# Forward pass of an SSD, gated MLP and HGRN trunk

A Trainium2 kernel in Tile, and a series of changes to it. Each change is traced through the code, then its result is given.

The kernel runs one token block of 512 through an SSD layer, a gated MLP, an HGRN layer and a second MLP, each phase with its own pool of temporaries. The projections that go through `mm3` split each fp32 operand into a high and a low part and add three TensorE products into one PSUM bank; `unit` loads a weight piece through `raws` and splits it into `whip` and `wlop`. In the HGRN phase `hcore` handles two heads per call and yields costs, and after each yield `fill` advances the generator `bg`, whose jobs `qf`, `vg` and `out0` trace one `mm3` per trip at 0.65. Program order is fixed for TensorE inside `tc.manual_schedule`; elsewhere the scheduler orders ready work by its dependencies, and a tile's slot passes on once all its accesses are done.

## The inputs

The reference program's inputs, by name, type and shape:

~~~text
x: float32 [1, 512, 1024]
p: float32 [2, 1, 512, 256]
ssd_w_in: float32 [1, 1024, 5152]
ssd_conv_w: float32 [1, 4, 3072]
ssd_conv_b: float32 [1, 3072]
ssd_dt_bias: float32 [1, 32]
ssd_a_log: float32 [1, 32]
ssd_d: float32 [1, 32]
ssd_norm_w: float32 [1, 2048]
ssd_w_out: float32 [1, 2048, 1024]
hgrn_w_in: float32 [1, 1024, 4096]
hgrn_lower_bounds: float32 [1, 1024]
hgrn_norm_w: float32 [1, 128]
hgrn_w_out: float32 [1, 1024, 1024]
ln_g: float32 [2, 2, 1024]
ln_b: float32 [2, 2, 1024]
mlp_w1: float32 [2, 1024, 4096]
mlp_w2: float32 [2, 4096, 1024]
ple_w_proj: float32 [2, 256, 1024]
ple_w_gate: float32 [2, 1024, 1024]
~~~

## The kernel

This version passes the check below. Parts that the changes do not touch are left out, as marked.

~~~python
from contextlib import ExitStack
import numpy as np
import concourse.bass as bass
from concourse import mybir
from concourse._compat import with_exitstack
F32 = mybir.dt.float32
F32R = mybir.dt.float32r
U8 = mybir.dt.uint8
AF = mybir.ActivationFunctionType
ALU = mybir.AluOpType
PSUM = bass.MemoryType.PSUM
P = 128
T = 512
NCH = 4
D = 1024
DI = 2048
NG = 4
FF = 4096
PLE = 256
ALPHA = 4.0 ** 0.25
EPS = 1e-5
LEAD = 100
RAWS = 3
FIRST = 1000
SOON = 40
EARLY = 60
PERIODS = ("TTTTTTTT",) + 3 * ("TTQTQTQTQTQTQTQ",) + ("QQQQQQQ",)
SUMS = (60, 300, 300, 300)
JOBS = "q2 q3 q4 q5 v2 q6 q7 v3 o".split()
FILL = (2.94, 1.15, 1.35, 1.95, 2.22)
VALUE_SUMS = 60
STEPS = (2.0, 2.0, 1.4, 1.33)
AHEAD = 6.0
LAST = 0.78
CONSTS = dict(ident=P, triu=P, eps=1, convw=96, convb=24, dskip=16, snw=16, dtc=2, hlb=8, hnw=1)
@with_exitstack
def trunk(ctx: ExitStack, tc, a):
    nc = tc.nc
    pool = lambda name, bufs, **kw: ctx.enter_context(tc.tile_pool(name=name, bufs=bufs, **kw))
    cpool = pool("consts", 1)
    raws = pool("raws", RAWS)
    whip = pool("whip", 6)
    wlop = pool("wlop", 6)
    b8 = pool("b8", 9)
    accp = pool("accp", 1)
    w4 = pool("w4", 2)
# ... lines 47 to 53 left out
    def nm(s):
        uid[0] += 1
        return f"{s}_{uid[0]}"
    def mk(p, shape, tag, dt=F32, **kw):
        return p.tile(list(shape), dt, tag=tag, name=nm(tag), **kw)
    def f32(t):
        return t.bitcast(F32)
    two = dict(xs=2, sz=2, cv=2, cm=2, cbm=2)
    mlp = dict(r=8, blk=2, sg=2)
    bufs = dict(ssd=dict(two, ss=2), mlp0=mlp, hgrn=dict(two, xs=4, sz=4, cv=4, y=2, pv=2, btok=2, sc=2, scb=2, qd=2), mlp1=mlp)
    phase = []
    def begin(name):
        if phase:
            phase[1].__exit__(None, None, None)
            phase.clear()
        phase.append(tc.tile_pool(name=name, bufs=1, reuse_waits="tile"))
        phase.append(phase[0].__enter__())
        phase.reverse()
        phase.append(bufs[name])
    def tmp(tag, shape, dt=F32):
        return mk(phase[0], shape, tag, dt, bufs=phase[2].get(tag, 1))
    def bank(p, tag):
        return mk(p, [P, T], tag)
    def bc(ap, axis, n):
        v = ap.unsqueeze(axis)
        shape = list(v.shape)
        shape[axis] = n
        return v.to_broadcast(shape)
    def unit(src, lead=LEAD):
        n = src.shape[1]
        with tc.high_priority(offset=lead):
            raw = mk(raws, [P, 1024], "raw")
            nc.sync.dma_start(raw[:, :n], src)
        return split(raw[:, :n], lead)
    def split(f, lead=LEAD):
        n = f.shape[1]
        with tc.high_priority(offset=lead):
            hi = mk(whip, [P, 1024], "whi", F32R)
            nc.scalar.copy(hi[:, :n], f)
            lo = mk(wlop, [P, 1024], "wlo", F32R)
            nc.vector.tensor_sub(lo[:, :n], f, f32(hi[:, :n]))
        return hi, lo
    def mm3(out, sh, sl, mh, ml, start, stop, **kw):
        nc.tensor.matmul(out, sh, mh, start=start, stop=False, **kw)
        nc.tensor.matmul(out, sh, ml, start=False, stop=False, **kw)
        nc.tensor.matmul(out, sl, mh, start=False, stop=stop, **kw)
    class Split:
        def __init__(self, n):
            self.hi = [mk(b8, [P, 4, T], "b8", F32R) for _ in range((n + 3) // 4)]
            self.lo = [mk(b8, [P, 4, T], "b8", F32R) for _ in range((n + 3) // 4)]
        def h(self, k, sl=slice(0, T)):
            return self.hi[k // 4][:, k % 4, sl]
        def l(self, k, sl=slice(0, T)):
            return self.lo[k // 4][:, k % 4, sl]
    def project(src, xs, ps, m=P, tok=slice(0, T)):
        hi, lo = src
        for k in range(8):
            c = slice(k * m, (k + 1) * m)
            mm3(ps[:m, tok], hi[:, c], lo[:, c], xs.h(k, tok), xs.l(k, tok), k == 0, k == 7)
    nc.gpsimd.memset(mk(pad, [P, 16], "pad"), 0.0)
    begin("ssd")
    acc = mk(accp, [P, NCH, D], "acc")
    with tc.high_priority(offset=FIRST):
        idle = tmp("sq", [P, T])
        nc.vector.memset(idle, 0.0)
# ... lines 119 to 122 left out
    four = [(mk(whip, [P, 2, T], "whi", F32R), mk(wlop, [P, 2, T], "wlo", F32R)) for _ in range(4)]
    with tc.high_priority(offset=FIRST):
        slots = [acc[:, k, :].rearrange("p (a t) -> p a t", a=2) for k in range(4)]
        slots += [mk(w4, [P, 2, T], "ab"[k % 2]) for k in range(4)]
        for k in range(8):
            nc.sync.dma_start(slots[k], a["xw"][k])
            if k == 3:
                dtw = mk(raws, [P, 1024], "raw")
                nc.sync.dma_start(dtw[:, :256], a["wdt"])
        for k in range(8):
            hi, lo = (v[:, k % 2, :] for v in four[k // 2])
            (nc.scalar.copy if k else nc.vector.tensor_copy)(x_s.h(k), slots[k][:, 0, :])
            nc.vector.tensor_sub(x_s.l(k), slots[k][:, 0, :], f32(x_s.h(k)))
            for i in range(0, T, T if k else 256):
                cs = slice(i, i + (T if k else 256))
                nc.scalar.copy(hi[:, cs], slots[k][:, 1, cs])
                nc.vector.tensor_sub(lo[:, cs], slots[k][:, 1, cs], f32(hi[:, cs]))
    cst = mk(cpool, [P, sum(CONSTS.values())], "cst")
    nc.sync.dma_start(cst, a["cst"])
    cols, at = {}, 0
    for name, n in CONSTS.items():
# ... lines 144 to 155 left out
    def ln_params(i):
        g = mk(w4, [P, D], "a")
        b = mk(w4, [P, D], "b")
        nc.sync.dma_start(g, a["ln"][2 * i : 2 * i + 1, :].to_broadcast([P, D]))
        nc.sync.dma_start(b, a["ln"][2 * i + 1 : 2 * i + 2, :].to_broadcast([P, D]))
        return g, b
    def layer_norm(i, c, gb, sums=None):
# ... lines 163 to 165 left out
        if sums is None:
# ... lines 167 to 169 left out
            nc.vector.bn_aggr(mv, st.rearrange("p a b -> p (a b)"))
            nc.scalar.activation(sd, mv[:, 1:2], AF.Sqrt, bias=eps)
        else:
            nc.vector.tensor_scalar(mv[:, 0:1], sums[:, c, 0:1], sums[:, c, 1:2], -1.0 / D, ALU.add, ALU.mult)
            sq = mk(sm, [P, 2], "lnsq")
            for h in range(2):
                nc.scalar.activation(
                    tmp("cbm" if i == 2 else "sg", [P, T]), src[:, h * 512 : (h + 1) * 512], AF.Square, bias=mv[:, 0:1], accum_out=sq[:, h : h + 1]
                )
            nc.vector.tensor_add(mv[:, 1:2], sq[:, 0:1], sq[:, 1:2])
            nc.scalar.activation(sd, mv[:, 1:2], AF.Sqrt, scale=1.0 / D, bias=eps)
        rs = mk(sm, [P, 1], "lnrs")
        nc.vector.reciprocal(rs, sd)
# ... lines 183 to 185 left out
    def transpose_split(src, dst, c):
        sl = slice(c * P, (c + 1) * P)
        for q in range(2):
# ... lines 189 to 192 left out
            v = pt.rearrange("p (j t) -> p j t", j=4)
            h = dst.hi[q][:, :, sl]
            with tc.high_priority(offset=SOON):
                nc.scalar.copy(h, v)
                nc.vector.tensor_sub(dst.lo[q][:, :, sl], v, f32(h))
            yield
    def out_part(units, n, xs, c, h, first, scale, last=False, sums=None):
        sl = slice(c * P, (c + 1) * P)
        ps = bank(psj, "pj")
        for k in range(n):
            hi, lo = units[k // 2]
            ks = slice((k % 2) * 512, (k % 2 + 1) * 512)
            mm3(ps, xs.h(k, sl), xs.l(k, sl), hi[:, ks], lo[:, ks], k == 0, k == n - 1)
        d = acc[:, c, h * 512 : (h + 1) * 512]
        with tc.high_priority(offset=SOON if last else 0):
            if scale is not None:
                nc.vector.scalar_tensor_tensor(d, ps, scale[:, c : c + 1], d, ALU.mult, ALU.add)
            elif first:
                nc.vector.scalar_tensor_tensor(d, d, ALPHA, ps, ALU.mult, ALU.add)
            elif sums is not None:
                nc.vector.tensor_tensor_reduce(d, ps, d, 1.0, 0.0, ALU.add, ALU.add, sums[:, c, h : h + 1])
            else:
                nc.vector.tensor_add(d, ps, d)
    def out_project(w, xs, first, after=None, turned=None, sums=None, scale=None):
        if after is not None:
            units = [unit(w[i]) for i in range(4)]
            for c in range(NCH):
                for h in range(2):
                    out_part(units[2 * h : 2 * h + 2], 4, xs, c, h, first, scale, True, sums)
                after(c)
                for _ in turned(c):
                    pass
        else:
            for h in range(2):
                units = [unit(w[2 * h + i]) for i in range(2)]
                for c in range(NCH):
                    out_part(units, 4, xs, c, h, first, scale)
    def norm(i):
        gb = ln_params(i)
        h_s = Split(8)
        sums = mk(sm, [P, NCH, 2], "lnsum") if i else None
        def chunk(c):
            with tc.high_priority(offset=SOON if c < 2 or i % 2 == 0 else 0):
                layer_norm(i, c, gb, sums)
        return h_s, chunk, lambda c: transpose_split(acc[:, c, :], h_s, c), sums
# ... lines 238 to 240 left out
        def put(name, f):
            hi, lo = blk[name][:, 0, ks, :], blk[name][:, 1, ks, :]
            nc.scalar.copy(hi, f)
            nc.vector.tensor_sub(lo, f, f32(hi))
# ... lines 245 to 257 left out
        def load(i, u, src):
            t[i][u] = tmp("r", [P, 1024])
            nc.sync.dma_start(t[i][u], src)
# ... lines 261 to 368 left out
        def turn(h, c):
            sl = slice(c * P, (c + 1) * P)
            pt = bank(pst, "pt")
            for j in range(4):
                nc.tensor.transpose(pt[:, j * P : (j + 1) * P], acc[:, c, h * 512 + j * P : h * 512 + (j + 1) * P], ident)
            v = pt.rearrange("p (j t) -> p j t", j=4)
            hh = x_n.hi[h][:, :, sl]
            nc.scalar.copy(hh, v)
            nc.scalar.copy(rows[c // 2][:, h, :, c % 2 * P : (c % 2 + 1) * P], v)
            nc.vector.tensor_sub(x_n.lo[h][:, :, sl], v, f32(hh))
        pps = {}
        def proj(c, pu, chunk=None, cs=slice(0, T)):
            ps = pps[c] = bank(*((psj, "pj") if c > 1 and pps else (psy, "py%d" % (c % 2))))
            sl = slice(c * P, (c + 1) * P) if chunk is None else slice(chunk * P, (chunk + 1) * P)
            for k in range(2):
                ks = slice(k * 512 + cs.start, k * 512 + cs.stop)
                mm3(ps[:, cs], p_s[0][:, k, sl], p_s[1][:, k, sl], pu[0][:, ks], pu[1][:, ks], k == 0, k == 1)
# ... lines 386 to 430 left out
        def put(f):
            t = mk(b8, [P, 2, 4, 256], "b8", F32R)
            nc.scalar.copy(t[:, 0], f)
            nc.vector.tensor_sub(t[:, 1], f, f32(t[:, 0]))
            return lambda k, c: tuple(t[:, i, k, c * P : (c + 1) * P] for i in range(2))
        def part(i, j):
            sl = lambda c: slice((2 * i + c) * P, (2 * i + c + 1) * P)
            return lambda k, c: (xs.h(4 * j + k, sl(c)), xs.l(4 * j + k, sl(c)))
        def product(x, us, banks, start, drain):
            for c in range(2):
                for k in range(4):
                    hi, lo = us[k // 2]
                    ks = slice(k % 2 * T, (k % 2 + 1) * T)
                    mm3(banks[c], *x(k, c), hi[:, ks], lo[:, ks], start and k == 0, k == 3, skip_group_check=True)
                with tc.high_priority(offset=SOON):
                    drain(c, banks[c])
        def first(i, j):
            return lambda c, ps: nc.scalar.copy(res[j][i][:, c], ps)
        def more(i, j):
            return lambda c, ps: nc.vector.tensor_add(res[j][i][:, c], ps, res[j][i][:, c])
# ... lines 451 to 528 left out
    def dt_tail():
        pt = bank(pst, "pt")
        for i, src in enumerate((dt, cs, wt)):
            nc.tensor.transpose(pt[:, i * P : (i + 1) * P], src, ident)
        t = mk(cpool, [P, 3, NCH, 32], "toks")
        nc.vector.tensor_copy(t, pt[:, : 3 * P].rearrange("p (i c h) -> p i c h", i=3, c=NCH))
        return t[:, 0], t[:, 2], t[:, 1]
    def conv_silu(ps, i, out):
        cv = tmp("cv", [P, T])
        nc.scalar.activation(cv, ps, AF.Identity, scale=convw[:, i, 3:4], bias=convb[:, i : i + 1])
        for k in range(3):
            d = 3 - k
            nc.vector.scalar_tensor_tensor(cv[:, d:], ps[:, : T - d], convw[:, i, k : k + 1], cv[:, d:], ALU.mult, ALU.add)
        nc.scalar.activation(out, cv, AF.Silu)
    wssd = a["wssd"]
    def projected(i):
        if i < 4:
            return first[i]
        ps = bank(psj, "pj")
        project(unit(wssd[i - 4]), x_s, ps)
        return ps
    def bc_group(g):
        bcm = []
        for which in range(2):
            ps = projected(10 * g + which)
            t = tmp(("bm", "cm")[which], [P, T])
            conv_silu(ps, 16 + 4 * which + g, t)
            bcm.append(t)
        return bcm
    def bc_prep(bcm):
# ... lines 559 to 562 left out
        btok = tmp("btok", [P, 3, P])
        nc.scalar.copy(btok, pt[:, : 3 * P].rearrange("p (c n) -> p c n", c=3))
        pc = bank(psy, "py0")
        for c in range(NCH):
            sl = slice(c * P, (c + 1) * P)
            nc.tensor.matmul(pc[:, sl], bm[:, sl], cm[:, sl], start=True, stop=True)
        cbm = tmp("cbm", [P, T])
        nc.vector.tensor_mul(
            cbm.rearrange("p (c l) -> p c l", c=NCH), pc.rearrange("p (c l) -> p c l", c=NCH), bc(triu, 1, NCH)
        )
        return btok, cbm, cm
    toks = []
    def xz(j):
        ps = projected(10 * (j // 4) + 2 + 2 * (j % 4))
        xs = tmp("xs", [P, T])
        conv_silu(ps, j, xs)
        if j == 1:
            toks.extend(dt_tail())
        ps = projected(10 * (j // 4) + 3 + 2 * (j % 4))
        sz = tmp("sz", [P, T])
        nc.scalar.activation(sz, ps, AF.Silu)
        return xs, sz
    def core(j, xs, sz, y, toks, btok, cbm, cm, ss=None):
        dt_tok, w_tok, cs_tok = toks
        csb = mk(w4, [P, 2, T], "a")
        nc.sync.dma_start(csb, bass.AP(tensor=csd.tensor, offset=csd.offset + 2 * j * T, ap=[[0, P], [T, 2], [1, T]]))
        pt = bank(pst, "pt")
        for c in range(NCH):
# ... lines 591 to 596 left out
        xw = tmp("xw", [P, 3, 2, 64])
        nc.vector.tensor_mul(xw, ptv[:, 0:3], bc(w_tok[:, 0:3, hs], 3, 64))
        nc.vector.tensor_mul(xdt4, ptv, bc(dt_tok[:, :, hs], 3, 64))
        pst_ = bank(psm, "pm")
        for c in range(3):
# ... lines 602 to 609 left out
        for c in range(1, 3):
            nc.vector.tensor_mul(pv[:, c], pv[:, c - 1], bc(cd[:, :, c], 2, 64))
            nc.vector.tensor_add(pv[:, c], stv[:, c], pv[:, c])
        m = mk(w4, [P, 2, T], "b")
# ... lines 614 to 619 left out
        nc.scalar.activation(m, m, AF.Exp)
        nc.vector.tensor_mul(m, m, bc(cbm, 1, 2))
        ecs = tmp("ecs", [P, 3 * P])
        for r in range(2):
# ... lines 624 to 644 left out
        nc.vector.tensor_add(y[:, P:], y[:, P:], ecs)
        nc.vector.tensor_mul(y, y, sz)
        return ri
    def sq_sum(y, ss):
        sq = tmp("ss" if ss is None else "sq", [P, T])
        nc.scalar.activation(sq, y, AF.Square)
        if ss is None:
            return sq
        nc.vector.tensor_add(ss, ss, sq)
        return ss
    def rms_group(ss):
        pr = bank(pst, "pt")
        for c in range(NCH):
            for r in range(0, P, 64):
                nc.tensor.matmul(
                    pr[r : r + 64, 64 * c : 64 * c + 64], ss[:, c * P + r : c * P + r + 64], ones_s, start=True, stop=True
                )
        ri = mk(sm, [P, NCH], "ri")
        nc.scalar.activation(ri, pr[:, : 64 * NCH].rearrange("p (c n) -> p c n", c=NCH)[:, :, 0], AF.Sqrt, bias=eps)
        nc.vector.reciprocal(ri, ri)
        return ri
    def ssd_out(g, s, ri, *after):
        out_project(a["wso"][4 * g : 4 * g + 4], s, False, *after, scale=ri)
    pend = None
    ys = None
# ... lines 670 to 672 left out
    for j in range(17):
        nbcm = bc_group(j // 4) if j % 4 == 0 and j < 16 else None
        cur = xz(j) if j < 16 else None
        if j == 4:
            nc.sync.dma_start(acc, a["x"])
            for c in range(NCH):
                nc.vector.tensor_scalar(acc[:, c, :], acc[:, c, :], ALPHA, None, ALU.mult)
        if pend is not None:
            i = j - 1
            if i % 4 == 0:
# ... lines 683 to 685 left out
            y = tmp("y", [P, T])
            due = bool(outs) and (i % 4 == 1 or i == 15) and i != 13
            ri = core(i, *pend, y, toks, *prep, outs[0][2] if due else None)
            w = snw[:, i : i + 1]
            nc.scalar.activation(ys.h(i % 4), y, AF.Copy, scale=w)
            nc.vector.scalar_tensor_tensor(ys.l(i % 4), y, w, f32(ys.h(i % 4)), ALU.mult, ALU.subtract)
            ss = sq_sum(y, ss)
            if i % 4 == 3:
                outs.append((i // 4, ys, ss))
            if due:
                ssd_out(*outs.pop(0)[:2], ri)
        if nbcm is not None:
            bcm = nbcm
        pend = cur
    h_s, *after = norm(0)
    g, s, ss = outs.pop(0)
    ssd_out(g, s, rms_group(ss), *after)
    begin("mlp0")
    x_s, rows, late = mlp_and_gate(0, h_s, False)
    made = {}
    with tc.manual_schedule(engines={mybir.EngineType.PE}):
        values4(x_s, rows, late)
    begin("hgrn")
    lmask = mk(cpool, [P, 8, 32], "lmask", U8)
    lmf = mk(raws, [P, 1024], "raw")[:, :256].rearrange("p (m l) -> p m l", m=8)
    nc.sync.dma_start(lmf, a["lmask"])
    nc.vector.tensor_copy(lmask, lmf)
    scs = [tmp("sc", [P, NCH, P]) for _ in range(2)]
    scbs = [tmp("scb", [P, NCH, 32]) for _ in range(2)]
    for t in scs + scbs:
        nc.gpsimd.memset(t, 0.0)
    lb0 = mk(cpool, [P, 8], "lb0")
    nc.vector.tensor_sub(lb0, hlb, hlb)
    nc.scalar.activation(lb0, lb0, AF.Exp)
    lbr = mk(cpool, [P, 8], "lbr")
    nc.vector.reciprocal(lbr, lb0)
    nc.vector.tensor_mul(lb0, lb0, lbr)
    lb = mk(cpool, [P, 8], "lb")
    nc.vector.tensor_sub(lb, lb0, lb0)
    lbc = mk(cpool, [P, 8], "lbc")
    nc.vector.tensor_scalar(lbc, lb, -1.0, 1.0, ALU.mult, ALU.add)
    def vg(i):
        pss = {}
        units = []
        res = [mk(w4, [P, 2, T], "ab"[half]) for half in range(2)]
        for j, c in ((j, c) for j in range(4) for c in range(NCH)):
            if j == len(units):
                units.append(unit(a["whvg"][4 * i + j]))
            if j == 0:
                pss[c] = bank(psj, "pj")
            hi, lo = units[j]
            sl = slice(c * P, (c + 1) * P)
            for k in range(2):
                ks = slice(k * 512, (k + 1) * 512)
                x = x_s.h(2 * j + k, sl), x_s.l(2 * j + k, sl)
                mm3(pss[c], *x, hi[:, ks], lo[:, ks], j + k == 0, j == 3 and k == 1)
                yield 0.65
            if j == 3:
                nc.scalar.copy(res[c // 2][:, c % 2], pss[c])
        for r in res:
            nc.scalar.activation(r[:, :, 256:], r[:, :, 256:], AF.Silu)
        made["vg", i] = res
    def qf(h):
        ps = []
        for w in range(2):
            hi, lo = unit(a["whq"][2 * h + w])
            ps.append(bank(psj, "pj"))
            for k in range(8):
                c = slice(k * P, (k + 1) * P)
                mm3(ps[w], hi[:, c], lo[:, c], x_s.h(k), x_s.l(k), k == 0, k == 7)
                yield 0.65
            if w == 0:
                q = tmp("xs", [P, T])
                nc.scalar.copy(q, ps[0])
        f = tmp("sz", [P, T])
        nc.scalar.activation(f, ps[1], AF.Sigmoid)
        nc.scalar.activation(f, f, AF.Identity, scale=lbc[:, h : h + 1], bias=lb[:, h : h + 1])
        kk = tmp("cv", [P, T])
        nc.scalar.activation(kk, ps[1], AF.Sigmoid, scale=-1.0)
        nc.scalar.activation(kk, kk, AF.Copy, scale=lbc[:, h : h + 1])
        made["qf", h] = q, f, kk
    def out0():
        for h in range(2):
            units = [unit(a["who"][2 * h + i]) for i in range(2)]
            for c in range(NCH):
                sl = slice(c * P, (c + 1) * P)
                ps = bank(psj, "pj")
                for k in range(4):
                    hi, lo = units[k // 2]
                    ks = slice((k % 2) * 512, (k % 2 + 1) * 512)
                    mm3(ps, halves[0].h(k, sl), halves[0].l(k, sl), hi[:, ks], lo[:, ks], k == 0, k == 3)
                    yield 0.65
                d = acc[:, c, h * 512 : (h + 1) * 512]
                nc.vector.scalar_tensor_tensor(d, d, ALPHA, ps, ALU.mult, ALU.add)
    def background():
        yield from qf(0)
        yield from qf(1)
        for job in JOBS:
            yield from {"v": vg, "q": qf}[job[0]](int(job[1])) if job != "o" else out0()
    bg = background()
    credit = [0.0]
    def need(*key):
        while key not in made:
            next(bg)
        return made[key]
    def fill(n):
        credit[0] += n
        while credit[0] > 0:
            n = next(bg, None)
            if n is None:
                return
            credit[0] -= n
    def blocks32(t):
        return t.rearrange("p (b u) -> p b u", u=32)
    def enter_heads(h0):
        R = range(2)
        q, f, kk = ([need("qf", h0 + r)[n] for r in R] for n in range(3))
        near = [tmp("qd", [P, T // 32, 88]) for r in R]
        qd = [t[:, :, 32:64] for t in near]
        for r in R:
            nc.vector.tensor_mul(qd[r], blocks32(q[r]), blocks32(f[r]))
            nc.scalar.copy(near[r][:, :, :32], blocks32(q[r]))
        made["core", h0] = q, f, kk, near, qd
    def hcore(h0, s, i0):
        R = range(2)
        if h0 == 0:
            enter_heads(0)
        q, f, kk, near, qd = made.pop(("core", h0))
        py = lambda r: bank(psy, "py%d" % r)
        tokens = lambda c, b: (slice(b, b + 32), slice(c * P + b, c * P + b + 32))
        def distant(r, u):
            sv = qd[r].rearrange("p k (s f u) -> p k s f u", f=4, u=u)
            tv = tot[r].rearrange("p (k s f) -> p k s f", k=T // 32, f=4)
            v2 = near[r][:, :, 64:80].rearrange("p k (s t u) -> p k s t u", t=2, u=u)
            v3 = near[r][:, :, 80:].rearrange("p k (s u) -> p k s u", u=u)
            for t in range(2):
                nc.vector.tensor_mul(v2[:, :, :, t], sv[:, :, :, 2 + t], bc(tv[:, :, :, 1 + t], 3, u))
            nc.vector.tensor_mul(v3, v2[:, :, :, 1], bc(tv[:, :, :, 1], 3, u))
        tot = f
        tots = [tmp("y", [P, T]) for r in R]
        toff = 0
        wide = {0: 0, 2: 32}
        keep = lambda to, mask, pc: nc.vector.copy_predicated(to, bc(mask, 1, NCH), pc)
        byblock = lambda t: t.rearrange("p (c b u) -> p c b u", c=NCH, u=32)
        for m in range(5):
            half = 1 << m
            if m in wide:
                pcs = [py(r) for r in R]
                for r in R:
                    distant(r, half)
            for r in R:
                if m not in wide and m < 4:
                    continue
                n = 88 - wide[m] if m in wide else 16
                for c in range(NCH):
                    for b in range(0, P, 32):
                        bs, ts = tokens(c, b)
                        if m in wide:
                            at, qs = n * c, near[r][:, ts.start // 32, wide[m] :]
                        else:
                            at, qs = 224 + n * c, qd[r][:, ts.start + 16 : ts.stop]
                        nc.tensor.matmul(pcs[r][bs, at : at + n], kk[r][:, ts], qs, start=True, stop=True)
            nb = T // (2 * half)
            nt = []
            for r in R:
                kv = kk[r].rearrange("p (b two u) -> p b two u", two=2, u=half)
                tv = tot[r].rearrange("p (b two) -> p b two", two=2)
                nc.vector.tensor_mul(kv[:, :, 0, :], kv[:, :, 0, :], bc(tv[:, :, 1], 2, half))
                if m < 4:
                    old = qd[r].rearrange("p k (s two u) -> p k s two u", two=2, u=half)
                    new = old if m < 3 else q[r].rearrange("p (k s two u) -> p k s two u", k=T // 32, two=2, u=half)
                    ta = tot[r].rearrange("p (k s two) -> p k s two", k=T // 32, two=2)[:, :, :, 0]
                    nc.vector.tensor_mul(new[:, :, :, 1], old[:, :, :, 1], bc(ta, 3, half))
                    if m == 3:
                        nc.scalar.copy(new[:, :, :, 0], old[:, :, :, 0])
                        qd[r] = q[r]
                else:
                    qv = qd[r].rearrange("p (b two u) -> p b two u", two=2, u=half)
                    nc.vector.tensor_mul(qv[:, :, 1, :], qv[:, :, 1, :], bc(tv[:, :, 0], 2, half))
                nt.append(tots[r][:, toff : toff + nb])
                nc.vector.tensor_mul(nt[r], tv[:, :, 0], tv[:, :, 1])
            toff += nb
            tot = nt
            if m == 4:
                far = [t.rearrange("p k l -> p (k l)")[:, : 96 * NCH].rearrange("p (c d u) -> p c d u", c=NCH, u=32) for t in near]
                for r in R:
                    qv, tv = byblock(qd[r]), tot[r].rearrange("p (c b) -> p c b", c=NCH)
                    nc.vector.tensor_mul(far[r][:, :, :2], qv[:, :, 2:], bc(tv[:, :, 1:3], 3, 32))
                    nc.vector.tensor_mul(far[r][:, :, 2], far[r][:, :, 1], bc(tv[:, :, 1], 2, 32))
            for r in R:
                sc, scb, pc = scs[r], scbs[r], pcs[r]
                if m in wide:
                    n = 88 - wide[m]
                    u = half
                    pc = pc[:, : n * NCH].rearrange("p (c l) -> p c l", c=NCH)
                    if m == 0:
                        keep(scb, lmask[:, 0], pc[:, :, :32])
                    pc = pc[:, :, 32 - wide[m] :]
                    m0 = 1 + 3 * (m // 2)
                    keep(scb, lmask[:, m0], pc[:, :, :32])
                    sv = scb.rearrange("p c (s f u) -> p c s f u", f=4, u=u)
                    mv = lmask.rearrange("p m (s f u) -> p m s f u", f=4, u=u)
                    v2 = pc[:, :, 32:48].rearrange("p c (s t u) -> p c s t u", t=2, u=u)
                    for t in range(2):
                        keep(sv[:, :, :, 2 + t], mv[:, m0 + 1, :, 2 + t], v2[:, :, :, t])
                    keep(sv[:, :, :, 3], mv[:, m0 + 2, :, 3], pc[:, :, 48:].rearrange("p c (s u) -> p c s u", u=u))
                elif m == 4:
                    pc = pc[:, 224:288].rearrange("p (c l) -> p c l", c=NCH)
                    keep(scb[:, :, 16:], lmask[:, 7, 16:], pc)
                    for b in range(0, P, 32):
                        bs = slice(b, b + 32)
                        nc.scalar.copy(sc[bs, :, bs], scb[bs])
            if m not in wide:
                yield FILL[0] * STEPS[m // 2]
        row = lambda k, odd: 32 * (3 - k if odd else k)
        first = lambda k: 288 + 128 * (k == 2)
        runs = [[(0, 0), (0, 2)], [(1, 0), (1, 2), (2, 1), (2, 3)], [(2, 0), (2, 2), (1, 1), (1, 3)], [(0, 1), (0, 3)]]
        runs = [[(k, c, b) for k, c in run for b in range(k + 1, 4)] for run in runs]
        for r in R:
            qv = byblock(qd[r])
            for group in zip(*runs):
                for k, c, b in group:
                    g, at, s0 = row(k, c % 2), first(k) + 32 * ((3 - k) * (c // 2) + b - k - 1), c * P + 32 * k
                    qs = qv[:, c, b] if b == k + 1 else far[r][:, c, 2 if k == 0 and b == 3 else b - 2]
                    nc.tensor.matmul(pcs[r][g : g + 32, at : at + 32], kk[r][:, s0 : s0 + 32], qs, start=True, stop=True)
        nt = []
        for r in R:
            kv, tv = byblock(kk[r]), tot[r].rearrange("p (c b) -> p c b", c=NCH)
            wv = tots[r][:, toff : toff + 2 * NCH].rearrange("p (c b) -> p c b", c=NCH)
            nt.append(tots[r][:, toff + 2 * NCH : toff + 3 * NCH])
            nc.vector.tensor_mul(wv[:, :, 1], tv[:, :, 2], tv[:, :, 3])
            nc.vector.tensor_mul(wv[:, :, 0], tv[:, :, 1], wv[:, :, 1])
            nc.vector.tensor_mul(kv[:, :, :2], kv[:, :, :2], bc(wv, 3, 32))
            nc.vector.tensor_mul(kv[:, :, 2], kv[:, :, 2], bc(tv[:, :, 3], 2, 32))
            nc.vector.tensor_mul(nt[r], tv[:, :, 0], wv[:, :, 0])
        heads = [t.rearrange("p (c b) -> p c b", c=NCH)[:, :, 0] for t in tot]
        tot = nt
        def settle(r):
            qv = byblock(qd[r])
            nc.vector.tensor_mul(qv[:, :, 1], qv[:, :, 1], bc(heads[r], 2, 32))
            nc.vector.tensor_mul(qv[:, :, 2:], far[r][:, :, 0::2], bc(bc(heads[r], 2, 2), 3, 32))
            for k in range(3):
                for odd in range(2):
                    g, n = row(k, odd), 96 - 32 * k
                    pc = pcs[r][g : g + 32, first(k) : first(k) + 2 * n].rearrange("p (c l) -> p c l", c=2)
                    nc.scalar.copy(scs[r][32 * k : 32 * k + 32, odd::2, 32 * (k + 1) :], pc)
        yield FILL[0] * STEPS[3]
        kt = []
        for r in R:
            pt = bank(pst, "pt")
            for c in range(3):
                nc.tensor.transpose(pt[:, c * P : (c + 1) * P], kk[r][:, c * P : (c + 1) * P], ident)
            kt.append(tmp("btok", [P, 3, P]))
            nc.scalar.copy(kt[r], pt[:, : 3 * P].rearrange("p (c k) -> p c k", c=3))
            settle(1 - r)
            yield FILL[1]
        res = need("vg", h0 // 2)
        v = lambda c, r: res[c // 2][:, c % 2, r * P : (r + 1) * P]
        sg = lambda c, r: res[c // 2][:, c % 2, 256 + r * P : 256 + (r + 1) * P]
        sv = []
        for r in R:
            pss = py(1) if r else bank(psm, "pm")
            for c in range(3):
                nc.tensor.matmul(pss[:, c * P : (c + 1) * P], kt[r][:, c, :], v(c, r), start=True, stop=True)
            sv.append(tmp("pv", [P, 3, P]))
            carried = nc.scalar.copy(sv[r][:, 0], pss[:, 0:P])
            for c in range(1, 3):
                nc.vector.scalar_tensor_tensor(
                    sv[r][:, c], sv[r][:, c - 1], tot[r][:, c : c + 1], pss[:, c * P : (c + 1) * P], ALU.mult, ALU.add
                )
            yield FILL[2]
        if h0 < 6:
            for r in R:
                need("qf", h0 + 2 + r)
            with tc.issue_after(carried.ins):
                enter_heads(h0 + 2)
        os = []
        for r in R:
            po = py(r)
            for c in range(NCH):
                sl = slice(c * P, (c + 1) * P)
                nc.tensor.matmul(po[:, sl], scs[r][:, c, :], v(c, r), start=True, stop=c == 0)
                if c:
                    nc.tensor.matmul(po[:, sl], qd[r][:, sl], sv[r][:, c - 1, :], start=False, stop=True)
            ms = mk(sm, [P, NCH], "hms")
            o = tmp("cbm", [P, NCH, P])
            for c in range(NCH):
                nc.scalar.activation(o[:, c, :], po[:, c * P : (c + 1) * P], AF.Square, accum_out=ms[:, c : c + 1])
            nc.scalar.activation(ms, ms, AF.Sqrt, scale=1.0 / P, bias=eps)
            ri = mk(sm, [P, NCH], "hri")
            nc.vector.reciprocal(ri, ms)
            for c in range(NCH):
                nc.vector.scalar_tensor_tensor(
                    o[:, c, :], po[:, c * P : (c + 1) * P], ri[:, c : c + 1], sg(c, r), ALU.mult, ALU.mult
                )
            os.append(o)
            yield FILL[3]
        for r in R:
            pt = bank(pst, "pt")
            for c in range(NCH):
                nc.tensor.transpose(pt[:, c * P : (c + 1) * P], os[r][:, c, :], ident)
            nc.scalar.activation(s.h(i0 + r), pt, AF.Copy, scale=hnw[:, 0:1])
            nc.vector.scalar_tensor_tensor(s.l(i0 + r), pt, hnw[:, 0:1], f32(s.h(i0 + r)), ALU.mult, ALU.subtract)
            yield FILL[4]
    halves = []
    with tc.manual_schedule(engines={mybir.EngineType.PE}):
        for h in range(0, 8, 2):
            if h % 4 == 0:
                halves.append(Split(4))
            if h == 0:
                need("qf", 1)
                fill(AHEAD)
            scale = 1.0 if h < 6 else LAST
            for n in hcore(h, halves[-1], h % 4):
                fill(n * scale)
        for _ in bg:
            pass
    h_s, *after = norm(2)
    out_project(a["who"][4:8], halves[1], False, *after)
    begin("mlp1")
    mlp_and_gate(1, h_s, True)
    phase[1].__exit__(None, None, None)
def _levels():
    i = np.arange(P)
    out = np.zeros((P, 8, 32), np.float32)
    s, l = i[:, None] % 32, i[None, :32]
    out[:, 0, :] = s == l
    for n, u in ((1, 1), (4, 4)):
        for d in range(3):
            out[:, n + d, :] = (s // u == l // u - d - 1) & (s // (4 * u) == l // (4 * u))
    out[:, 7, :] = (s < 16) & (l >= 16)
    return out
def _tiles_m(w):
    k, m = w.shape
    return np.ascontiguousarray(w.reshape(k // P, P, m // P, P).transpose(2, 1, 0, 3)).reshape(m // P, P, k)
def _tiles_g(w):
    k = w.shape[0]
    v = w.reshape(k // 512, 2, 2, P, 2, 512).transpose(0, 4, 1, 3, 2, 5)
    return np.ascontiguousarray(v).reshape(k // 128, P, D)
def _tiles_h(w):
    k = w.shape[0]
    v = w.reshape(k // 256, 2, P, 2, 512).transpose(3, 0, 2, 1, 4)
    return np.ascontiguousarray(v).reshape(k // 128, P, D)
def _tiles_vg(wv, wg):
    v = np.stack([wv, wg]).reshape(2, 4, 2, P, 4, 256).transpose(4, 1, 3, 2, 0, 5)
    return np.ascontiguousarray(v).reshape(16, P, 1024)
def _cols(v):
    return np.ascontiguousarray(v.reshape(-1, P).T)
def _rows(v):
    return np.ascontiguousarray(v.reshape(-1, P, v.shape[1]).transpose(1, 0, 2))
def kernel(**inputs):
# ... lines 1037 to 1055 left out
    dtc = np.tile(np.stack([g["ssd_dt_bias"][0], g["ssd_a_log"][0]], axis=1), (4, 1))
# ... lines 1057 to 1069 left out
    arrays = {
# ... lines 1071 to 1074 left out
        "wso": _tiles_g(g["ssd_w_out"][0]),
        "whq": np.stack([t[h] for h in range(8) for t in (tq, tf)]),
        "whvg": _tiles_vg(hv, hg),
        "who": _tiles_g(g["hgrn_w_out"][0]),
        "cst": np.concatenate([consts[n] for n in CONSTS], axis=1),
        "lmask": _levels(),
# ... lines 1081 to 1090 left out
    for name, v in arrays.items():
        v = np.ascontiguousarray(v)
        feeds[f"in_{name}"] = v
        args[name] = nc.dram_tensor(f"in_{name}", v.shape, mybir.dt.from_np(v.dtype), kind="ExternalInput").ap()
    args["csd"] = nc.dram_tensor("csd", (32, T), F32).ap()
    args["out"] = nc.dram_tensor("out_0", (T, D), F32, kind="ExternalOutput").ap()
    with _tile.TileContext(nc) as tc:
        trunk(tc, args)
    r = _run(nc, [feeds], core_ids=[0])
    return r.results[0]["out_0"].reshape(1, T, D)
~~~

## The check

Each version is built for the chip and then run in the instruction-level simulator with its race detector on. The run must end, and the outputs must be finite and agree with the reference within bounds. A version can fail by a data race (a PSUM bank conflict among them), a semaphore race, a deadlock, NaN or inf, wrong values, a read of memory that it has not written, or a refusal by the build. The simulator fills memory that was never written with NaN and refuses most reads of bytes that still belong to an earlier tile. Tile gives a tile its slot at its first write; tiles of one tag take their slots in the order in which the code first writes them, while other ready work may be reordered; a deadlock over slots is found when the kernel is built.

## Change 1, to the kernel above

~~~diff
--- before.py
+++ after.py
@@ -804,7 +804,7 @@
         qd = [t[:, :, 32:64] for t in near]
         for r in R:
             nc.vector.tensor_mul(qd[r], blocks32(q[r]), blocks32(f[r]))
-            nc.scalar.copy(near[r][:, :, :32], blocks32(q[r]))
+            tc.keep_in_program_order(nc.scalar.copy(near[r][:, :, :32], blocks32(q[r])))
         made["core", h0] = q, f, kk, near, qd
     def hcore(h0, s, i0):
         R = range(2)
@@ -955,10 +955,7 @@
                 )
             yield FILL[2]
         if h0 < 6:
-            for r in R:
-                need("qf", h0 + 2 + r)
-            with tc.issue_after(carried.ins):
-                enter_heads(h0 + 2)
+            enter_heads(h0 + 2)
         os = []
         for r in R:
             po = py(r)
~~~

The change marks the `nc.scalar.copy` into `near` with `tc.keep_in_program_order` and calls `enter_heads(h0 + 2)` without the preceding `need` loop and `tc.issue_after`. Two things are to be checked: whether every wait of the pinned copies is met by work that does not itself wait behind them on the Scalar queue, and whether `need` inside `enter_heads` still completes both `qf` jobs before `q`, `f` and `kk` are read.

`enter_heads(h0 + 2)` is traced after both `sv` rounds and both `settle` calls. A pinned copy reads `q[r]`, written by the earlier `nc.scalar.copy(q, ps[0])`, and fills a `near` tile of tag `qd`, which has two slots. The current pair's tiles leave those slots after the `far` matmuls and the multiplies in `settle`, all traced earlier.

One older Scalar instruction waits on later work. In `hcore(0)` 49 trips of `JOBS` are traced by this call, so the `q` copy of `qf(4)`, which precedes trip 41, waits for an `xs` slot until the `po` matmuls of `r` = 0 have read `qd[0]`. Those need `scs`, `v`, `qd`, `sv` and a bank that `settle` empties, all from instructions traced before the pinned copies. No ring forms.

`q, f, kk = ([need("qf", h0 + r)[n] for r in R] for n in range(3))` calls `need` for both heads at `n` = 0, and `need` returns only once `made` holds the key. The removed loop made the same two calls.

Verdict: it passes the check.

Result: the version passed the check.

## Change 2, to the kernel above

This one passes the check and is taken as given; a later change starts from it.

~~~diff
--- before.py
+++ after.py
@@ -31,6 +31,7 @@
 VALUE_SUMS = 60
 STEPS = (2.0, 2.0, 1.4, 1.33)
 AHEAD = 6.0
+READY = 4
 LAST = 0.78
 CONSTS = dict(ident=P, triu=P, eps=1, convw=96, convb=24, dskip=16, snw=16, dtc=2, hlb=8, hnw=1)
 @with_exitstack
@@ -724,6 +725,23 @@
     nc.vector.tensor_sub(lb, lb0, lb0)
     lbc = mk(cpool, [P, 8], "lbc")
     nc.vector.tensor_scalar(lbc, lb, -1.0, 1.0, ALU.mult, ALU.add)
+    sources = []
+    raised, ready = [], []
+    def lift():
+        if sources:
+            raw = mk(raws, [P, 1024], "raw")
+            with tc.high_priority(offset=LEAD):
+                nc.sync.dma_start(raw, sources.pop(0))
+            raised.append(raw)
+    def feed(n=1):
+        while n and raised and len(ready) < READY:
+            ready.append(split(raised.pop(0), 0))
+            lift()
+            n -= 1
+    def take():
+        if not ready:
+            feed()
+        return ready.pop(0)
     def vg(i):
         pss = {}
         units = []
~~~

## Change 3, on top of change 2

~~~diff
--- before.py
+++ after.py
@@ -26,7 +26,7 @@
 EARLY = 60
 PERIODS = ("TTTTTTTT",) + 3 * ("TTQTQTQTQTQTQTQ",) + ("QQQQQQQ",)
 SUMS = (60, 300, 300, 300)
-JOBS = "q2 q3 q4 q5 v2 q6 q7 v3 o".split()
+JOBS = "q2 q3 v2 q4 q5 q6 q7 v3 o".split()
 FILL = (2.94, 1.15, 1.35, 1.95, 2.22)
 VALUE_SUMS = 60
 STEPS = (2.0, 2.0, 1.4, 1.33)
@@ -795,6 +795,9 @@
                     yield 0.65
                 d = acc[:, c, h * 512 : (h + 1) * 512]
                 nc.vector.scalar_tensor_tensor(d, d, ALPHA, ps, ALU.mult, ALU.add)
+    for job in ["q0", "q1"] + JOBS:
+        name, n = {"v": ("whvg", 4), "q": ("whq", 2), "o": ("who", 4)}[job[0]]
+        sources += [a[name][n * int(job[1:] or 0) + j] for j in range(n)]
     def background():
         yield from qf(0)
         yield from qf(1)
@@ -815,6 +818,14 @@
             credit[0] -= n
     def blocks32(t):
         return t.rearrange("p (b u) -> p b u", u=32)
+    def distant(near, qd, tot, u):
+        sv = qd.rearrange("p k (s f u) -> p k s f u", f=4, u=u)
+        tv = tot.rearrange("p (k s f) -> p k s f", k=T // 32, f=4)
+        v2 = near[:, :, 64:80].rearrange("p k (s t u) -> p k s t u", t=2, u=u)
+        v3 = near[:, :, 80:].rearrange("p k (s u) -> p k s u", u=u)
+        for t in range(2):
+            nc.vector.tensor_mul(v2[:, :, :, t], sv[:, :, :, 2 + t], bc(tv[:, :, :, 1 + t], 3, u))
+        nc.vector.tensor_mul(v3, v2[:, :, :, 1], bc(tv[:, :, :, 1], 3, u))
     def enter_heads(h0):
         R = range(2)
         q, f, kk = ([need("qf", h0 + r)[n] for r in R] for n in range(3))
@@ -822,23 +833,15 @@
         qd = [t[:, :, 32:64] for t in near]
         for r in R:
             nc.vector.tensor_mul(qd[r], blocks32(q[r]), blocks32(f[r]))
+            distant(near[r], qd[r], f[r], 1)
+        for r in R:
             nc.scalar.copy(near[r][:, :, :32], blocks32(q[r]))
         made["core", h0] = q, f, kk, near, qd
     def hcore(h0, s, i0):
         R = range(2)
-        if h0 == 0:
-            enter_heads(0)
         q, f, kk, near, qd = made.pop(("core", h0))
         py = lambda r: bank(psy, "py%d" % r)
         tokens = lambda c, b: (slice(b, b + 32), slice(c * P + b, c * P + b + 32))
-        def distant(r, u):
-            sv = qd[r].rearrange("p k (s f u) -> p k s f u", f=4, u=u)
-            tv = tot[r].rearrange("p (k s f) -> p k s f", k=T // 32, f=4)
-            v2 = near[r][:, :, 64:80].rearrange("p k (s t u) -> p k s t u", t=2, u=u)
-            v3 = near[r][:, :, 80:].rearrange("p k (s u) -> p k s u", u=u)
-            for t in range(2):
-                nc.vector.tensor_mul(v2[:, :, :, t], sv[:, :, :, 2 + t], bc(tv[:, :, :, 1 + t], 3, u))
-            nc.vector.tensor_mul(v3, v2[:, :, :, 1], bc(tv[:, :, :, 1], 3, u))
         tot = f
         tots = [tmp("y", [P, T]) for r in R]
         toff = 0
@@ -849,8 +852,6 @@
             half = 1 << m
             if m in wide:
                 pcs = [py(r) for r in R]
-                for r in R:
-                    distant(r, half)
             for r in R:
                 if m not in wide and m < 4:
                     continue
@@ -890,16 +891,20 @@
                     qv, tv = byblock(qd[r]), tot[r].rearrange("p (c b) -> p c b", c=NCH)
                     nc.vector.tensor_mul(far[r][:, :, :2], qv[:, :, 2:], bc(tv[:, :, 1:3], 3, 32))
                     nc.vector.tensor_mul(far[r][:, :, 2], far[r][:, :, 1], bc(tv[:, :, 1], 2, 32))
-            for r in R:
+            if m == 1:
+                for r in R:
+                    distant(near[r], qd[r], tot[r], 4)
+            for r in R if m not in wide else ():
                 sc, scb, pc = scs[r], scbs[r], pcs[r]
-                if m in wide:
-                    n = 88 - wide[m]
-                    u = half
+                if m < 4:
+                    w = m - 1
+                    n = 88 - wide[w]
+                    u = 1 << w
                     pc = pc[:, : n * NCH].rearrange("p (c l) -> p c l", c=NCH)
-                    if m == 0:
+                    if w == 0:
                         keep(scb, lmask[:, 0], pc[:, :, :32])
-                    pc = pc[:, :, 32 - wide[m] :]
-                    m0 = 1 + 3 * (m // 2)
+                    pc = pc[:, :, 32 - wide[w] :]
+                    m0 = 1 + 3 * (w // 2)
                     keep(scb, lmask[:, m0], pc[:, :, :32])
                     sv = scb.rearrange("p c (s f u) -> p c s f u", f=4, u=u)
                     mv = lmask.rearrange("p m (s f u) -> p m s f u", f=4, u=u)
@@ -914,6 +919,7 @@
                         bs = slice(b, b + 32)
                         nc.scalar.copy(sc[bs, :, bs], scb[bs])
             if m not in wide:
+                feed()
                 yield FILL[0] * STEPS[m // 2]
         row = lambda k, odd: 32 * (3 - k if odd else k)
         first = lambda k: 288 + 128 * (k == 2)
@@ -956,6 +962,8 @@
             kt.append(tmp("btok", [P, 3, P]))
             nc.scalar.copy(kt[r], pt[:, : 3 * P].rearrange("p (c k) -> p c k", c=3))
             settle(1 - r)
+            if r:
+                feed()
             yield FILL[1]
         res = need("vg", h0 // 2)
         v = lambda c, r: res[c // 2][:, c % 2, r * P : (r + 1) * P]
@@ -966,17 +974,15 @@
             for c in range(3):
                 nc.tensor.matmul(pss[:, c * P : (c + 1) * P], kt[r][:, c, :], v(c, r), start=True, stop=True)
             sv.append(tmp("pv", [P, 3, P]))
-            carried = nc.scalar.copy(sv[r][:, 0], pss[:, 0:P])
+            nc.scalar.copy(sv[r][:, 0], pss[:, 0:P])
             for c in range(1, 3):
                 nc.vector.scalar_tensor_tensor(
                     sv[r][:, c], sv[r][:, c - 1], tot[r][:, c : c + 1], pss[:, c * P : (c + 1) * P], ALU.mult, ALU.add
                 )
             yield FILL[2]
         if h0 < 6:
-            for r in R:
-                need("qf", h0 + 2 + r)
-            with tc.issue_after(carried.ins):
-                enter_heads(h0 + 2)
+            enter_heads(h0 + 2)
+        feed()
         os = []
         for r in R:
             po = py(r)
@@ -1004,14 +1010,18 @@
                 nc.tensor.transpose(pt[:, c * P : (c + 1) * P], os[r][:, c, :], ident)
             nc.scalar.activation(s.h(i0 + r), pt, AF.Copy, scale=hnw[:, 0:1])
             nc.vector.scalar_tensor_tensor(s.l(i0 + r), pt, hnw[:, 0:1], f32(s.h(i0 + r)), ALU.mult, ALU.subtract)
+            feed()
             yield FILL[4]
     halves = []
-    with tc.manual_schedule(engines={mybir.EngineType.PE}):
+    with tc.manual_schedule(engines={mybir.EngineType.PE, mybir.EngineType.Activation, mybir.EngineType.DVE}):
+        for _ in range(RAWS):
+            lift()
+        feed(3)
         for h in range(0, 8, 2):
             if h % 4 == 0:
                 halves.append(Split(4))
             if h == 0:
-                need("qf", 1)
+                enter_heads(0)
                 fill(AHEAD)
             scale = 1.0 if h < 6 else LAST
             for n in hcore(h, halves[-1], h % 4):
~~~

The change fixes program order on Activation and DVE, moves `v2` earlier, prefetches weights through `feed`, and moves `distant` and the masked copies to other steps. Two things are to be checked: whether every slot first written by `feed`, `unit` and `vg(2)` is freed by work earlier in the fixed order, and whether `near` and `pcs` hold the right level's data at the moved reads.

Nothing calls `take`. `feed(3)` splits three raised tiles and lifts three more; the first `feed()` in `hcore` splits a fourth, and then `len(ready) < READY` is false. One raised tile awaits a split; the others have no reader and free their slots after loading, which leaves `unit` two of three. Pairs in `ready` have no reader past their own `tensor_sub`. `vg(2)` spans trips 33 to 64 and first writes `res` just before trip 59. `need` ran trip 1 and the credits of `AHEAD` and `hcore(0)`, 39.126 at 0.65, pay 61 more; trips 59 to 62 fall in its last fill, after every `v` and `sg` read of block 0. The `q` copy of `qf(4)` precedes trip 73, after `hcore(0)`, so its `xs` slot is freed by earlier work too.

Level 0 of `distant` uses `f` and the fresh `qd`, unchanged until `m` = 0. Level `u` = 4 runs at `m` = 1 after `tot = nt`, and no matmul of `m` = 1 reads `near`. The masked copies at `m` = 1 precede the new `pcs` of `m` = 2. Those at `m` = 3 read columns 0 to 223, while `m` = 4 later writes from 224.

Verdict: it passes the check.

Result: the version passed the check.

## Change 4, on top of change 3

~~~diff
--- before.py
+++ after.py
@@ -26,7 +26,7 @@
 EARLY = 60
 PERIODS = ("TTTTTTTT",) + 3 * ("TTQTQTQTQTQTQTQ",) + ("QQQQQQQ",)
 SUMS = (60, 300, 300, 300)
-JOBS = "q2 q3 v2 q4 q5 q6 q7 v3 o".split()
+JOBS = "q2 q3 q4 q5 v2 q6 q7 v3 o".split()
 FILL = (2.94, 1.15, 1.35, 1.95, 2.22)
 VALUE_SUMS = 60
 STEPS = (2.0, 2.0, 1.4, 1.33)
@@ -748,7 +748,7 @@
         res = [mk(w4, [P, 2, T], "ab"[half]) for half in range(2)]
         for j, c in ((j, c) for j in range(4) for c in range(NCH)):
             if j == len(units):
-                units.append(unit(a["whvg"][4 * i + j]))
+                units.append(take())
             if j == 0:
                 pss[c] = bank(psj, "pj")
             hi, lo = units[j]
@@ -766,7 +766,7 @@
     def qf(h):
         ps = []
         for w in range(2):
-            hi, lo = unit(a["whq"][2 * h + w])
+            hi, lo = take()
             ps.append(bank(psj, "pj"))
             for k in range(8):
                 c = slice(k * P, (k + 1) * P)
@@ -784,7 +784,7 @@
         made["qf", h] = q, f, kk
     def out0():
         for h in range(2):
-            units = [unit(a["who"][2 * h + i]) for i in range(2)]
+            units = [take() for i in range(2)]
             for c in range(NCH):
                 sl = slice(c * P, (c + 1) * P)
                 ps = bank(psj, "pj")
~~~

The change makes `vg`, `qf` and `out0` draw their weights from `take` and returns `v2` in `JOBS` to its place after `q5`. Two things are to be checked: whether the order of `sources` matches the order of the `take` calls, and whether the `xs` slot that `qf(4)` writes is released by work placed before that write in Activation's fixed order.

`sources` is built by walking `["q0", "q1"] + JOBS`, and `background` walks `qf(0)`, `qf(1)` and the same `JOBS`. Each `qf` takes two pieces, each `vg` and `out0` four, through lists popped from the front, so the pieces match.

Tag `xs` has four slots, filled by `qf(0)` to `qf(3)`. With `q4` third in `JOBS`, its `nc.scalar.copy(q, ps[0])` is traced just before trip 41. `need` ran trip 1, and the credits 6.0, 5.88, 5.88, 4.116 and 3.9102 pay 40 more, so the copy lands in the fill after `yield FILL[0] * STEPS[3]` of `hcore(0)`.

Activation now runs in program order and stops at that copy. The tiles of heads 0 and 1 are `qd` since `m` = 3 and are still to be read by the `po` matmuls; those of heads 2 and 3 wait for `enter_heads(2)`. The `po` matmuls need `sv[r]`, hence `nc.scalar.copy(sv[r][:, 0], pss[:, 0:P])` and the copy into `kt[r]`, both behind the stopped copy. No slot frees, later splits stall there too, and the circle is closed.

Verdict: it deadlocks.

Result: the version deadlocked.

~~~text
DeadlockException: Deadlock detected!
Tile raw_1205_7275 (needed by I-7276, InstDMACopy from kernel.py::734) is waiting for a slot of tag 'raw' of pool 'raws' (bufs=3); all of that tag's slots are held by raw_1185_6985, raw_1193_7081, raw_1198_7169.
Tile xs_1202_7269 (needed by I-7270, InstTensorCopy from kernel.py::777) is waiting for a slot of tag 'xs' of pool 'hgrn' (bufs=4); all of that tag's slots are held by xs_1156_6759, xs_1161_6817, xs_1174_6899, xs_1194_7095.
If the tiles on a line above must be live at the same time, raise bufs= for their tag or give some of them another tag.
  line 1125, in kernel: with _tile.TileContext(nc) as tc:
~~~

## Change 5, on top of change 3

~~~diff
--- before.py
+++ after.py
@@ -733,6 +733,10 @@
             with tc.high_priority(offset=LEAD):
                 nc.sync.dma_start(raw, sources.pop(0))
             raised.append(raw)
+    due = []
+    def flush():
+        while due:
+            due.pop(0)()
     def feed(n=1):
         while n and raised and len(ready) < READY:
             ready.append(split(raised.pop(0), 0))
@@ -748,8 +752,10 @@
         res = [mk(w4, [P, 2, T], "ab"[half]) for half in range(2)]
         for j, c in ((j, c) for j in range(4) for c in range(NCH)):
             if j == len(units):
-                units.append(unit(a["whvg"][4 * i + j]))
+                units.append(take())
             if j == 0:
+                if c == 2:
+                    flush()
                 pss[c] = bank(psj, "pj")
             hi, lo = units[j]
             sl = slice(c * P, (c + 1) * P)
@@ -760,13 +766,15 @@
                 yield 0.65
             if j == 3:
                 nc.scalar.copy(res[c // 2][:, c % 2], pss[c])
-        for r in res:
-            nc.scalar.activation(r[:, :, 256:], r[:, :, 256:], AF.Silu)
-        made["vg", i] = res
+        def finish():
+            for r in res:
+                nc.scalar.activation(r[:, :, 256:], r[:, :, 256:], AF.Silu)
+            made["vg", i] = res
+        due.append(finish)
     def qf(h):
         ps = []
         for w in range(2):
-            hi, lo = unit(a["whq"][2 * h + w])
+            hi, lo = take()
             ps.append(bank(psj, "pj"))
             for k in range(8):
                 c = slice(k * P, (k + 1) * P)
@@ -784,7 +792,7 @@
         made["qf", h] = q, f, kk
     def out0():
         for h in range(2):
-            units = [unit(a["who"][2 * h + i]) for i in range(2)]
+            units = [take() for i in range(2)]
             for c in range(NCH):
                 sl = slice(c * P, (c + 1) * P)
                 ps = bank(psj, "pj")
@@ -919,6 +927,7 @@
                         bs = slice(b, b + 32)
                         nc.scalar.copy(sc[bs, :, bs], scb[bs])
             if m not in wide:
+                flush()
                 feed()
                 yield FILL[0] * STEPS[m // 2]
         row = lambda k, odd: 32 * (3 - k if odd else k)
@@ -953,6 +962,7 @@
                     g, n = row(k, odd), 96 - 32 * k
                     pc = pcs[r][g : g + 32, first(k) : first(k) + 2 * n].rearrange("p (c l) -> p c l", c=2)
                     nc.scalar.copy(scs[r][32 * k : 32 * k + 32, odd::2, 32 * (k + 1) :], pc)
+        feed()
         yield FILL[0] * STEPS[3]
         kt = []
         for r in R:
@@ -962,8 +972,6 @@
             kt.append(tmp("btok", [P, 3, P]))
             nc.scalar.copy(kt[r], pt[:, : 3 * P].rearrange("p (c k) -> p c k", c=3))
             settle(1 - r)
-            if r:
-                feed()
             yield FILL[1]
         res = need("vg", h0 // 2)
         v = lambda c, r: res[c // 2][:, c % 2, r * P : (r + 1) * P]
@@ -1010,6 +1018,8 @@
                 nc.tensor.transpose(pt[:, c * P : (c + 1) * P], os[r][:, c, :], ident)
             nc.scalar.activation(s.h(i0 + r), pt, AF.Copy, scale=hnw[:, 0:1])
             nc.vector.scalar_tensor_tensor(s.l(i0 + r), pt, hnw[:, 0:1], f32(s.h(i0 + r)), ALU.mult, ALU.subtract)
+            if r:
+                flush()
             feed()
             yield FILL[4]
     halves = []
@@ -1028,6 +1038,7 @@
                 fill(n * scale)
         for _ in bg:
             pass
+        flush()
     h_s, *after = norm(2)
     out_project(a["who"][4:8], halves[1], False, *after)
     begin("mlp1")
~~~

The change draws weights through `take`, defers the `Silu` of `vg` and its `made` entry to `flush`, and moves a `feed` call. Two things are to be checked: whether `flush` sets `made["vg", i]` before `need("vg", h0 // 2)` would exhaust `bg`, and whether the `w4` slots that `vg(2)` writes are released by work earlier in the fixed Activation and DVE order.

`vg` puts `finish` in `due` when it is resumed after its 32nd trip. `vg(2)` spans trips 33 to 64, so that happens at trip 65, in the fill after `m` = 1 of `hcore(2)`, which runs to trip 71. The `flush()` at `m` = 3 sets the entry, and `need("vg", 2)` comes in `hcore(4)`. `vg(3)` spans 129 to 160; its `finish` is queued in the last fill of `hcore(4)`, which reaches 164, and the `flush()` at `m` = 1 of `hcore(6)` precedes `need("vg", 3)`. `bg` is never run dry by `need`.

`w4` has two slots per tag. `vg(2)` first writes `res` at `nc.scalar.copy(res[c // 2][:, c % 2], pss[c])` before trip 59. The last fill of `hcore(0)` covers trips 59 to 62, after the `po` matmuls and the `sg` reads of block 0, so its slots are freed by earlier work.

Each `take` draws a pair whose `split` is already traced, and after the first three each `lift` follows a `split` that empties one of three `raws` slots. At most four pairs in `ready` and two in use fit the six slots of `whip` and `wlop`, and the `q` copy of `qf(4)` precedes trip 73, after `hcore(0)` has read its `xs` tiles.

Verdict: it passes the check.

Result: the version passed the check.

## Change 6, on top of change 3

~~~diff
--- before.py
+++ after.py
@@ -748,7 +748,7 @@
         res = [mk(w4, [P, 2, T], "ab"[half]) for half in range(2)]
         for j, c in ((j, c) for j in range(4) for c in range(NCH)):
             if j == len(units):
-                units.append(unit(a["whvg"][4 * i + j]))
+                units.append(take())
             if j == 0:
                 pss[c] = bank(psj, "pj")
             hi, lo = units[j]
@@ -766,7 +766,7 @@
     def qf(h):
         ps = []
         for w in range(2):
-            hi, lo = unit(a["whq"][2 * h + w])
+            hi, lo = take()
             ps.append(bank(psj, "pj"))
             for k in range(8):
                 c = slice(k * P, (k + 1) * P)
@@ -784,7 +784,7 @@
         made["qf", h] = q, f, kk
     def out0():
         for h in range(2):
-            units = [unit(a["who"][2 * h + i]) for i in range(2)]
+            units = [take() for i in range(2)]
             for c in range(NCH):
                 sl = slice(c * P, (c + 1) * P)
                 ps = bank(psj, "pj")
@@ -962,8 +962,6 @@
             kt.append(tmp("btok", [P, 3, P]))
             nc.scalar.copy(kt[r], pt[:, : 3 * P].rearrange("p (c k) -> p c k", c=3))
             settle(1 - r)
-            if r:
-                feed()
             yield FILL[1]
         res = need("vg", h0 // 2)
         v = lambda c, r: res[c // 2][:, c % 2, r * P : (r + 1) * P]
@@ -974,7 +972,7 @@
             for c in range(3):
                 nc.tensor.matmul(pss[:, c * P : (c + 1) * P], kt[r][:, c, :], v(c, r), start=True, stop=True)
             sv.append(tmp("pv", [P, 3, P]))
-            nc.scalar.copy(sv[r][:, 0], pss[:, 0:P])
+            carried = nc.scalar.copy(sv[r][:, 0], pss[:, 0:P])
             for c in range(1, 3):
                 nc.vector.scalar_tensor_tensor(
                     sv[r][:, c], sv[r][:, c - 1], tot[r][:, c : c + 1], pss[:, c * P : (c + 1) * P], ALU.mult, ALU.add
~~~

The change makes `vg`, `qf` and `out0` take weights from `take`, removes the `feed` call after `settle`, and names one copy `carried`. Two things are to be checked: whether the pairs in `ready` and those in use never need more than the six slots of `whip` and `wlop`, and whether each `take` returns the piece of `sources` that its caller expects.

`feed` splits only while `len(ready) < READY`, so after the split of piece i at most pieces i-3 to i lie in `ready`, and piece i needs the slot of piece i-6. A `qf` job takes its second pair after eight trips on the first, `vg` takes one per eight trips, and `out0` takes two at once after finishing the two before. When piece i-4 has been taken, every matmul on piece i-6 is therefore traced, and TensorE runs in that order. Four ready and two in use fit six slots. After the first three, each `lift` follows a `split`, so three `raws` slots suffice.

`sources`, `raised` and `ready` are all popped from the front. `sources` lists `whq` twice per `q` job, `whvg[4 * n + j]` for `v2` and `v3`, and `who[0]` to `who[3]`: 16 + 8 + 4 = 28 pieces. `background` runs the jobs in that order, one at a time, with as many takes.

With `v2` before `q4`, the `q` copy of `qf(4)` precedes trip 73, while `hcore(0)` ends at trip 62, so its `xs` slot is free. `carried` has no reader.

Verdict: it passes the check.

Result: the version passed the check.

## Change 7, on top of change 3

~~~diff
--- before.py
+++ after.py
@@ -733,6 +733,10 @@
             with tc.high_priority(offset=LEAD):
                 nc.sync.dma_start(raw, sources.pop(0))
             raised.append(raw)
+    due = []
+    def flush():
+        while due:
+            due.pop(0)()
     def feed(n=1):
         while n and raised and len(ready) < READY:
             ready.append(split(raised.pop(0), 0))
@@ -748,7 +752,7 @@
         res = [mk(w4, [P, 2, T], "ab"[half]) for half in range(2)]
         for j, c in ((j, c) for j in range(4) for c in range(NCH)):
             if j == len(units):
-                units.append(unit(a["whvg"][4 * i + j]))
+                units.append(take())
             if j == 0:
                 pss[c] = bank(psj, "pj")
             hi, lo = units[j]
@@ -760,13 +764,16 @@
                 yield 0.65
             if j == 3:
                 nc.scalar.copy(res[c // 2][:, c % 2], pss[c])
-        for r in res:
-            nc.scalar.activation(r[:, :, 256:], r[:, :, 256:], AF.Silu)
-        made["vg", i] = res
+        def finish():
+            for r in res:
+                nc.scalar.activation(r[:, :, 256:], r[:, :, 256:], AF.Silu)
+            made["vg", i] = res
+        due.append(finish)
     def qf(h):
+        flush()
         ps = []
         for w in range(2):
-            hi, lo = unit(a["whq"][2 * h + w])
+            hi, lo = take()
             ps.append(bank(psj, "pj"))
             for k in range(8):
                 c = slice(k * P, (k + 1) * P)
@@ -775,16 +782,18 @@
             if w == 0:
                 q = tmp("xs", [P, T])
                 nc.scalar.copy(q, ps[0])
-        f = tmp("sz", [P, T])
-        nc.scalar.activation(f, ps[1], AF.Sigmoid)
-        nc.scalar.activation(f, f, AF.Identity, scale=lbc[:, h : h + 1], bias=lb[:, h : h + 1])
-        kk = tmp("cv", [P, T])
-        nc.scalar.activation(kk, ps[1], AF.Sigmoid, scale=-1.0)
-        nc.scalar.activation(kk, kk, AF.Copy, scale=lbc[:, h : h + 1])
-        made["qf", h] = q, f, kk
+        def finish():
+            f = tmp("sz", [P, T])
+            nc.scalar.activation(f, ps[1], AF.Sigmoid)
+            nc.scalar.activation(f, f, AF.Identity, scale=lbc[:, h : h + 1], bias=lb[:, h : h + 1])
+            kk = tmp("cv", [P, T])
+            nc.scalar.activation(kk, ps[1], AF.Sigmoid, scale=-1.0)
+            nc.scalar.activation(kk, kk, AF.Copy, scale=lbc[:, h : h + 1])
+            made["qf", h] = q, f, kk
+        due.append(finish)
     def out0():
         for h in range(2):
-            units = [unit(a["who"][2 * h + i]) for i in range(2)]
+            units = [take() for i in range(2)]
             for c in range(NCH):
                 sl = slice(c * P, (c + 1) * P)
                 ps = bank(psj, "pj")
@@ -807,7 +816,10 @@
     credit = [0.0]
     def need(*key):
         while key not in made:
-            next(bg)
+            if due:
+                flush()
+            else:
+                next(bg)
         return made[key]
     def fill(n):
         credit[0] += n
@@ -919,6 +931,7 @@
                         bs = slice(b, b + 32)
                         nc.scalar.copy(sc[bs, :, bs], scb[bs])
             if m not in wide:
+                flush()
                 feed()
                 yield FILL[0] * STEPS[m // 2]
         row = lambda k, odd: 32 * (3 - k if odd else k)
@@ -953,6 +966,7 @@
                     g, n = row(k, odd), 96 - 32 * k
                     pc = pcs[r][g : g + 32, first(k) : first(k) + 2 * n].rearrange("p (c l) -> p c l", c=2)
                     nc.scalar.copy(scs[r][32 * k : 32 * k + 32, odd::2, 32 * (k + 1) :], pc)
+        feed()
         yield FILL[0] * STEPS[3]
         kt = []
         for r in R:
@@ -962,8 +976,6 @@
             kt.append(tmp("btok", [P, 3, P]))
             nc.scalar.copy(kt[r], pt[:, : 3 * P].rearrange("p (c k) -> p c k", c=3))
             settle(1 - r)
-            if r:
-                feed()
             yield FILL[1]
         res = need("vg", h0 // 2)
         v = lambda c, r: res[c // 2][:, c % 2, r * P : (r + 1) * P]
@@ -1010,6 +1022,8 @@
                 nc.tensor.transpose(pt[:, c * P : (c + 1) * P], os[r][:, c, :], ident)
             nc.scalar.activation(s.h(i0 + r), pt, AF.Copy, scale=hnw[:, 0:1])
             nc.vector.scalar_tensor_tensor(s.l(i0 + r), pt, hnw[:, 0:1], f32(s.h(i0 + r)), ALU.mult, ALU.subtract)
+            if r:
+                flush()
             feed()
             yield FILL[4]
     halves = []
@@ -1028,6 +1042,7 @@
                 fill(n * scale)
         for _ in bg:
             pass
+        flush()
     h_s, *after = norm(2)
     out_project(a["who"][4:8], halves[1], False, *after)
     begin("mlp1")
~~~

The change draws weights through `take` and defers the closing Activation work of `vg` and `qf`, with their `made` entries, to `flush`. Two things are to be checked: whether `need` obtains every `made` entry before `bg` is exhausted, and whether the `psj` bank `ps[1]` of `qf(3)` is read by its `finish` before `vg(2)` needs that bank in program order.

`need` calls `flush()` while `due` holds anything and `next(bg)` otherwise. A `qf` or `vg` job resumed after its last trip puts its `finish` in `due`, and `out0` ends `JOBS`, so each entry is set before `bg` could run out.

A `[P, T]` fp32 bank fills one of the eight 2 KiB banks that the Trainium skill (PSUM — Partial Sum Buffer) gives. Tags `py0`, `py1`, `pm` and `pt` need one each, and `vg` keeps four `pss` open, so `pj` has exactly four. `finish` of `qf(3)` enters `due` before trip 33, in the fill after `m` = 4, whose `flush()` has passed. Trips 33, 35 and 37 open `pss[0]` to `pss[2]`; with `ps[1]` of `qf(3)` unread, all four banks are held. Trip 39, in the fill after `yield FILL[0] * STEPS[3]`, needs a fifth for `pss[3]`.

TensorE stops there. `ps[1]` is read by the `Sigmoid` traced at `need("qf", 3)` in `enter_heads(2)`. Ahead of it on Activation stands the copy into `kt[r]`, which waits for transposes of `kk[r]` behind trip 39 on TensorE. The circle is closed.

Verdict: it deadlocks.

Result: the version deadlocked.

~~~text
DeadlockException: Deadlock detected!
Tile pj_1207_7267 (needed by I-7268, InstMatmult from kernel.py::98) is waiting for a slot of tag 'pj' of pool 'psj' (bufs=4); all of that tag's slots are held by pj_1195_7097, pj_1201_7182, pj_1202_7189, pj_1206_7260.
Tile raw_1218_7346 (needed by I-7347, InstDMACopy from kernel.py::734) is waiting for a slot of tag 'raw' of pool 'raws' (bufs=3); all of that tag's slots are held by raw_1193_7081, raw_1198_7169, raw_1205_7255.
If the tiles on a line above must be live at the same time, raise bufs= for their tag or give some of them another tag.
  line 1140, in kernel: with _tile.TileContext(nc) as tc:
~~~

## Change 8, on top of change 3

~~~diff
--- before.py
+++ after.py
@@ -748,7 +748,7 @@
         res = [mk(w4, [P, 2, T], "ab"[half]) for half in range(2)]
         for j, c in ((j, c) for j in range(4) for c in range(NCH)):
             if j == len(units):
-                units.append(unit(a["whvg"][4 * i + j]))
+                units.append(take())
             if j == 0:
                 pss[c] = bank(psj, "pj")
             hi, lo = units[j]
~~~

The change makes `vg` draw its weights from `take`, while `qf` and `out0` still call `unit`. Two things are to be checked: whether the pairs that `take` returns to `vg` hold the `whvg` pieces of block `i`, and whether the `raws` slots that `unit` needs are free while tiles in `raised` wait for their `split`.

`sources` begins with `whq[0]` to `whq[3]` for `q0` and `q1`, and `qf` never draws from `ready`. The four takes of `vg(2)` therefore return those four pieces where `whvg[8]` to `whvg[11]` belong. Both kinds fill a `[P, 1024]` tile, so nothing refuses them; the values would be wrong. This fault would show only in a run, and the build stops first.

`raws` has three slots. Three `lift` calls fill them; `feed(3)` splits these tiles and lifts pieces four to six, which hold all three slots. Piece four is split at the `feed()` of `m` = 1 in `hcore(0)`. The takes of `vg(2)` at trips 33 and 41 let the calls after `settle` and after `enter_heads(2)` split pieces five and six.

Before all of these, `enter_heads(0)` runs `hi, lo = unit(a["whq"][2 * h + w])`, whose load needs a fourth `raws` slot. Activation, in program order, stops at that unit's `nc.scalar.copy(hi[:, :n], f)`. The splits that would free a slot stand behind this copy on Activation, so the load never starts.

Verdict: it deadlocks.

Result: the version deadlocked.

~~~text
DeadlockException: Deadlock detected!
Tile raw_1155_6734 (needed by I-6735, InstDMACopy from kernel.py::87) is waiting for a slot of tag 'raw' of pool 'raws' (bufs=3); all of that tag's slots are held by raw_1146_6718, raw_1149_6724, raw_1152_6730.
If the tiles on a line above must be live at the same time, raise bufs= for their tag or give some of them another tag.
  line 1125, in kernel: with _tile.TileContext(nc) as tc:
~~~
